# A change to a kernel

A Trainium2 kernel in raw Bass. Each change is traced through the code before it is run; then its result is given, and at the end why.

## The inputs

From the reference program:

~~~python
D_MODEL = 1024
BATCH = 1
SEQ = 512
DEPTH = 1
N_HEADS = 16
HEAD_DIM = 64
N_KV = 4
HPG = N_HEADS // N_KV
ATTN_DIM = N_HEADS * HEAD_DIM
KV_DIM = N_KV * HEAD_DIM
CMP_BLOCK = 32
CMP_STRIDE = 16
CMP_HIDDEN = 256
SEL_BLOCK = 64
N_SEL = 16
WINDOW = 512
Q_BLOCK = 128
FORCE_BONUS = 1e4
LRU_WIDTH = 1024
LRU_BLOCKS = 16
LRU_BW = LRU_WIDTH // LRU_BLOCKS
CONV_W = 4
LRU_C = 8.0
D_FF = -(-8 * D_MODEL // 768) * 256
IN_DIM = ATTN_DIM + 6 * KV_DIM + 3 * N_HEADS + 2 * LRU_WIDTH + 2 * D_MODEL
EPS = 1e-6
DEPTH_2 = 2
GRID_W = 64
ROPE_THETA = 10000.0
NEG_INF = -1e30
N_GROUPS = 4
GROUP_WIDTH = D_MODEL // N_GROUPS
MIX_WIDTH = N_GROUPS * GROUP_WIDTH
D_FF_2 = 256 * ((8 * D_MODEL // 3 + 255) // 256)
NA_HEAD_DIM = 64
NA_HEADS = GROUP_WIDTH // NA_HEAD_DIM
NA_KH = 8
NA_KW = 16
MLA_HEADS = 4
MLA_V = GROUP_WIDTH // MLA_HEADS
MLA_NOPE = 64
MLA_ROPE = 32
MLA_Q_RANK = D_MODEL // 4
MLA_KV_RANK = D_MODEL // 8
DIFF_HEADS = 4
DIFF_V = GROUP_WIDTH // DIFF_HEADS
def setup_inputs(seed=0):
    out = dict(first_inputs(seed))
    for name, value in second_inputs(seed + 1).items():
        if name != "x":
            out[name + "_2"] = value
    return out
def setup_inputs(seed=0):
    import zlib
    import numpy as np
    out = dict(_drawn_inputs(seed))
    spreads = {}
    factors = {'norm1_g': 4.44,
     'q_norm_g': 8.0,
     'k_norm_g': 8.0,
     'cmp_pos_k': 8.0,
     'cmp_b1_k': 8.0,
     'cmp_b2_k': 8.0,
     'cmp_b1_v': 6.263,
     'cmp_b2_v': 3.48,
     'lru_ba': 8.0,
     'lru_bi': 8.0,
     'norm2_g': 3.509,
     'na_q_norm_2': 4.889,
     'na_k_norm_2': 4.862,
     'mla_q_lat_norm_2': 4.467,
     'mla_q_norm_2': 5.121,
     'mla_k_norm_2': 4.423,
     'diff_q_norm_2': 5.297,
     'diff_k_norm_2': 7.058,
     'diff_subln_2': 2.979,
     'gqa_q_norm_2': 6.218,
     'gqa_k_norm_2': 5.61,
     'ffn2_norm_2': 2.892,
     't5_bias_2': 3.555,
     'na_rpb_2': 4.652}
    for name, (base, spread) in spreads.items():
        noise = np.random.default_rng([zlib.crc32(name.encode()), seed]).standard_normal(out[name].shape)
        drawn = base * np.exp(spread * noise) if base else spread * noise
        out[name] = __import__('jax').numpy.asarray(drawn.astype(out[name].dtype))
    for name, factor in factors.items():
        out[name] = (out[name] * factor).astype(out[name].dtype)
    return out
~~~

## The kernel

This version passes the check below. Parts that the changes do not touch are left out, as marked.

~~~python
from contextlib import ExitStack
import math
import numpy as np
import concourse.bass as bass
from concourse import mybir
F32 = mybir.dt.float32
F32R = mybir.dt.float32r
ACT = mybir.ActivationFunctionType
ALU = mybir.AluOpType
AX = mybir.AxisListType
P = 128
T = 512
# ... lines 13 to 21 left out
NH, NG, HPG, HD = 16, 4, 4, 64
ATT = NH * HD
KV = NG * HD
CMP_L, CMP_S, CMP_H = 32, 16, 256
# ... lines 26 to 42 left out
MQ, MKV, MN, MR = 256, 128, 64, 32
MD = MN + MR
# ... lines 45 to 48 left out
        self.sem, self.total, self.base = sem, 0, 0
    def up(self, times=1, by=1):
        self.total += times * by
        return self.sem, by
    def at(self, n):
        return self.sem, n + self.base
# ... lines 55 to 59 left out
    rows, at = {}, [0, 0]
    def add(t, name, n):
        rows[name] = (t, at[t])
# ... lines 63 to 86 left out
NORM1_HEADS = 32
# ... lines 88 to 91 left out
PAD = 3
def window(table, i, rows=P):
    return table[0:rows, i:i + 1 + PAD, :].rearrange("p i h -> p (i h)")
def constants():
# ... lines 96 to 100 left out
    def head_tables(chunks, heads, dims):
        into = np.zeros((P, len(chunks) + PAD, heads), f)
        back = np.zeros((P, len(chunks), P), f)
        for i, (rows, h0) in enumerate(chunks):
# ... lines 105 to 111 left out
    into, back = np.zeros((P, 8 + PAD, 32), f), np.zeros((P, 8, P), f)
# ... lines 113 to 138 left out
    large = exact + (np.log(np.maximum(n, 1).astype(f) / f(exact)) / f(math.log(MAXDIST / exact))
                     * f(half - exact)).astype(np.int32)
    bucket = np.where(rel > 0, half, 0) + np.where(n < exact, n, np.minimum(large, half - 1))
    c["onehot"] = (np.arange(BUCKETS)[:, None] == bucket[None, :]).astype(f)
    def angles(pos, dim):
        inv = np.exp(f(-math.log(10000.0)) * np.arange(0, dim, 2, dtype=f) / f(dim)).astype(f)
        return pos.astype(f)[None, :] * inv[:, None]
    tok = np.arange(T)
    a = np.zeros((P, T), f)
    a[64:96] = np.tile(angles(tok, MR), (2, 1))
    c["mlacos"], c["mlasin"] = np.cos(a).astype(f), np.sin(a).astype(f)
# ... lines 150 to 164 stand in the diff
def plan_weights(k, w):
    plan = []
# ... lines 167 to 170 left out
    def halves(m, col_a, col_b):
        def view(h):
            return lambda s: s.rearrange("p (c m) -> p c m", c=KC)[:, :, 64 * h:64 * h + 64]
        unit((view(0), m[:, :, col_a:col_a + 64]), (view(1), m[:, :, col_b:col_b + 64]))
# ... lines 175 to 291 left out
def first_unit(k, pe, first):
    sem, total = first
# ... lines 294 to 303 left out
    def _(pe):
        pe.drain().then_inc(k.pe_finished.sem, 1)
        for other in ("scalar", "vector", "gpsimd") if pe_waits else ():
            pe.wait_ge(done[other], n)
    @k.block.scalar
    def _(act):
        act.drain().then_inc(k.act_finished.sem, 1)
        for other in ("tensor", "vector", "gpsimd"):
            act.wait_ge(done[other], n)
    @k.block.vector
    def _(dve):
        dve.drain().then_inc(k.dve_finished.sem, 1)
        for other in ("tensor", "scalar", "gpsimd"):
            dve.wait_ge(done[other], n)
    @k.block.gpsimd
    def _(pool):
        pool.drain().then_inc(k.pool_finished.sem, 1)
        for other in ("tensor", "scalar", "vector"):
            pool.wait_ge(done[other], n)
    stage(k)
def update(k, make, write, written, gain, units=0, close=None):
# ... lines 325 to 329 left out
    def _(pe):
        for j in range(KC):
            make(pe, j)
# ... lines 333 to 403 left out
def add_product(k, hi, lo, kcs, scale, ready, order=None):
    nc, n0, c0, per = k.nc, k.unit, k.chunk, len(kcs)
    sem, total = ready.all()
# ... lines 407 to 410 left out
        at = 0
# ... lines 412 to 425 left out
def ffn(k, scale, gain, closed=None, close=None, out=None):
# ... lines 427 to 429 left out
        def sb(name, shape, dt=F32):
            return mem.enter_context(nc.sbuf_tensor(k.name(name), shape, dt))
        uhi, ulo = sb("uhi", [P, FC, T], F32R), sb("ulo", [P, FC, T], F32R)
        gate, up, th = sb("gate", [P, 2, T]), sb("up", [P, 2, T]), sb("th", [P, 2, T])
        n0, c0, loops = k.unit, k.chunk, FC // 2
        bank = [k.bank[(c0 + u) % 4] for u in range(4)]
# ... lines 436 to 515 left out
    bank = lambda c: k.bank[(c0 + c) % 4]
# ... lines 517 to 618 left out
    k.nc.tensor.matmul(k.bank[5 - i % 2][0:item["rows"], :], back[:, item["norm"], 0:item["rows"]],
                       parts[:, :], start=True, stop=True).then_inc(*k.spread_done.up())
# ... lines 621 to 626 left out
        for e, src in enumerate(chunk["turn"][b:b + 4]):
# ... lines 628 to 631 left out
def copy_tiles(k, act, chunk):
    for b in range(0, len(chunk["turn"]), 4):
# ... lines 634 to 637 left out
        src = k.bank[6 + j % 2][:, :].rearrange("p (e c) -> p e c", e=4)[:, :, 0:width]
        if "heads" in chunk:
            src = src.rearrange("p e (h d) -> p e h d", h=chunk["heads"])
        k.nc.scalar.copy(chunk["tiles"][:, b:b + 4], src).then_inc(k.tiles_copied.sem, 1)
def head_scales(k, rn, parts, heads):
# ... lines 643 to 645 left out
    def _(act):
        act.wait_ge(*used)
        nc.scalar.activation(rn[0:heads, :], k.bank[4][0:heads, :], ACT.Sqrt, bias=k.eps[0:heads, 0:1])\
            .then_inc(*k.std_ready.up())
    ready = k.std_ready.all()
    @k.block.vector
    def _(dve):
        dve.wait_ge(*ready)
        nc.vector.reciprocal(rn[0:heads, :], rn[0:heads, :]).then_inc(*k.rn_ready.up())
    inverted = k.rn_ready.all()
    @k.block.scalar
    def _(act):
        act.wait_ge(*inverted)
        nc.scalar.copy(parts[0:heads, :], rn[0:heads, :]).then_inc(*k.rn_split.up())
    high = k.rn_split.all()
    @k.block.vector
    def _(dve):
# ... lines 663 to 674 stand in the diff
        def spread(i):
            if i >= 2:
                pe.wait_ge(*k.xn_done.at(i - 1))
            spread_scale(k, items[i], i, back, parts)
        spread(0)
# ... lines 680 to 742 stand in the diff
    sb = lambda name, shape: mem.enter_context(nc.sbuf_tensor(k.name(name), shape, F32))
    prob, probT = sb("prob", [P, 2, T]), sb("probT", [P, 3, T])
# ... lines 745 to 747 left out
    n, ahead, back, late = len(steps), 4, 2, 7
# ... lines 749 to 753 left out
    def _(pe):
        def scores(t):
            if t >= 4:
                pe.wait_ge(*(k.exp_done if steps[t - 4]["bias"] is None else k.low_done).at(t - 3))
# ... lines 758 to 762 left out
            last.then_inc(*k.qk_done.up())
        def turn(t):
            pe.wait_ge(*k.exp_done.at(t + 1))
            if t >= 2:
                pe.wait_ge(*k.pt_copied.at(t - 1))
# ... lines 768 to 858 left out
    def _(pool):
        for a, g in enumerate(adds):
            pool.wait_ge(*k.o_read.at(g + 1))
            if a >= 1:
                pool.wait_ge(*k.o_added.at(a))
            out = groups[g]["out"]
            nc.gpsimd.tensor_tensor(out, out, part[:, a % 2, :].rearrange("p (t d) -> p t d", t=TB), ALU.add)\
                .then_inc(*k.o_added.up())
# ... lines 867 to 885 left out
def load_x(k, w, xtok, squares, start):
    nc = k.nc
    plan_landings(k, k.plan)
    rows, gain = start
    group = lambda i: slice(2 * i * P, 2 * (i + 1) * P)
    @k.block.vector
    def _(dve):
        nc.vector.memset(k.eps[:, :], EPS)
        nc.vector.memset(k.vecrows[:, :, :], 0.0).then_inc(*k.vec_zeroed.up())
        nc.vector.memset(k.rpbpad[:, :], 0.0).then_inc(*k.small_ready.up())
    @k.block.scalar
    def _(act):
        act.dma_start(k.ident[:, :], k.consts["ident"]).then_inc(*k.start_landed.up(by=16))
        act.dma_start(rows[:, :], bass.AP(w["norm1_g"].tensor, w["norm1_g"].offset, [[P, KC], [1, P]]))\
            .then_inc(*k.start_landed.up(by=16))
        act.dma_start(k.ones[:, :], k.consts["ones"]).then_inc(*k.ones_landed.up(by=16))
    def load_group(i):
        @k.block.sync
        def _(sp):
            sp.dma_start(xtok[:, :, group(i)], w["x"][0].rearrange("(b p) c -> p b c", p=P)[:, :, group(i)])\
                .then_inc(k.x_landed[i], 16)
# ... lines 907 to 925 left out
    def _(act):
        def copy(j):
            act.wait_ge(*k.x_turned.at(j + 1))
            nc.scalar.copy(k.xT[:, j, :], k.bank[4 + j % 4][:, :]).then_inc(*k.x_odd.up())
# ... lines 930 to 954 left out
    def _(dve):
        def copy(j):
            dve.wait_ge(*k.x_turned.at(j + 1))
            nc.vector.tensor_copy(k.xT[:, j, :], k.bank[4 + j % 4][:, :]).then_inc(*k.x_new.up())
# ... lines 959 to 1032 left out
    def _(pool):
        pool.wait_ge(k.small_ready.sem, 2)
        pool.dma_start(k.na_dram, k.rpbpad[:, :]).then_inc(k.tables_out, 16)
        pool.wait_ge(k.t5_ready.sem, 2)
        pool.dma_start(k.t5_dram, k.t5row[0:4, :]).then_inc(k.tables_out, 16)
def vector(k, name, row=0):
    t, at = k.rows[name]
    return k.vec[:, t, at + row:P]
def first_block(k, w):
    nc = k.nc
    with ExitStack() as block_mem:
        def sb(name, shape, dt=F32, mem=block_mem, side=None):
            return mem.enter_context(nc.sbuf_tensor(k.name(name), shape, dt, side=side))
        with ExitStack() as att_mem:
# ... lines 1047 to 1054 left out
            with ExitStack() as scale_mem:
                ssb = lambda name, shape, dt=F32: sb(name, shape, dt, scale_mem, "right")
                back = ssb("back1", [P, 12, P], F32R)
                scales = ssb("rn1", [NORM1_HEADS, T]), ssb("rparts1", [P, T], F32R)
# ... lines 1059 to 1087 left out
                def _(pool):
                    pool.dma_start(bias[:, :, :], k.consts["cmpbias"]).then_inc(*k.stage_landed.up(by=16))
                    pool.dma_start(mask[:, :, :], k.consts["cmpmask"]).then_inc(*k.stage_landed.up(by=16))
                    pool.dma_start(dist[:, :], k.consts["dist"]).then_inc(*k.stage_landed.up(by=16))
# ... lines 1092 to 1113 left out
def first_projection(k, mem, otok, kT, vals, gates, dhi, dlo, back, scales):
    nc = k.nc
    sb = lambda name, shape: mem.enter_context(nc.sbuf_tensor(k.name(name), shape, F32))
    into, tmp, both = sb("into1", [P, 12 + PAD, NORM1_HEADS]), sb("proj", [P, 2, T]), sb("both", [P, 2, CMP_S, 32])
    @k.block.gpsimd
    def _(pool):
        for b in range(2):
            pool.memset(vals[b][:, :, :, HD], 1.0).then_inc(*k.q_zero.up())
        pool.dma_start(into[:, :, :], k.consts["into1"]).then_inc(*k.stage_landed.up(by=16))
        pool.dma_start(back[:, :, :], k.consts["back1"].bitcast(F32R)).then_inc(*k.stage_landed.up(by=16))
    k.stage_ready = k.stage_landed.all()
    pos, swapped = [vector(k, "cmp_pos_k"), vector(k, "cmp_pos_v")], sb("swapped", [P, 2, 16])
    @k.block.vector
    def _(dve):
        nc.vector.memset(scales[1][2 * NORM1_HEADS:P, :].bitcast(F32), 0.0).then_inc(*k.parts_zeroed.up())
        for b in range(2):
            for e in range(2):
                nc.vector.tensor_copy(swapped[64 * e:64 * e + 64, b, :], pos[b][64 - 64 * e:P - 64 * e, 0:16])\
                    .then_inc(*k.small_ready.up())
        dve.wait_ge(*k.small_ready.all())
# ... lines 1134 to 1140 left out
        chunks.append(dict(rows=P, dest=raw_queries(otok, c), norm=c))
# ... lines 1142 to 1147 left out
    chunks.append(dict(rows=3 * NH, dest=tmp[0:3 * NH, 0, :], turn_rows=(0, 3 * NH),
                       turn=[tmp[0:3 * NH, 0, i * P:(i + 1) * P] for i in range(TB)], tiles=gates[:, :, :]))
    project(k, chunks, into, NORM1_HEADS)
    head_scales(k, *scales, NORM1_HEADS)
def first_norms(k, otok, q, kT, back, scales):
    nc = k.nc
    gain = k.std[:, 0:1]
    @k.block.vector
    def _(dve):
        nc.vector.tensor_scalar(gain, vector(k, "q_norm_g")[:, 0:1], -HD ** -0.5, None, ALU.mult)\
            .then_inc(*k.small_ready.up())
        dve.wait_ge(*k.small_ready.all())
# ... lines 1160 to 1166 stand in the diff
    dve.wait_ge(*k.q_high.all())
    k.nc.vector.tensor_tensor(stacked[HD - rows.start:P - rows.start, h % 2, :], q[rows, c, :],
                              stacked[rows, h % 2, :].bitcast(F32), ALU.subtract).then_inc(*k.q_parts.up())
def key_parts(k, dve, kT, keys, g, b):
    rows, _ = query_rows(HPG * g)
    halves = (rows, slice(HD - rows.start, P - rows.start))
    src, hi, lo = kT[rows, 2 * b + g // 2, :], keys[:, g % 2, b, 0, :], keys[:, g % 2, b, 1, :]
    for to in halves:
        last = k.nc.vector.tensor_copy(hi[to], src)
    last.then_inc(*k.k_high.up())
    dve.wait_ge(*k.k_high.all())
    for to in halves:
# ... lines 1179 to 1182 left out
    def _(dve):
        for b in range(2):
            key_parts(k, dve, kT, keys, 0, b)
            head_parts(k, dve, q, stacked, b)
def causal_attention(k, mem, q, dist, kT, vals, gates, otok, stacked, keys):
    nc = k.nc
    sb = lambda name, shape, dt=F32: mem.enter_context(nc.sbuf_tensor(k.name(name), shape, dt))
# ... lines 1190 to 1223 left out
    bank = lambda c: k.bank[4 + c % 4]
# ... lines 1225 to 1240 left out
    def _(act):
        for c in range(KC):
            act.wait_ge(*k.side_turned.at(c + 1))
            nc.scalar.copy(hi[:, c, :], bank(c)[:, :]).then_inc(*k.side_hi.up())
    @k.block.vector
    def _(dve):
        for c in range(KC):
            dve.wait_ge(*k.side_hi.at(c + 1))
            nc.vector.tensor_tensor(lo[:, c, :], bank(c)[:, :], hi[:, c, :].bitcast(F32), ALU.subtract)\
                .then_inc(*k.side_lo.up())
def spread(ap, n, at=None):
# ... lines 1252 to 1256 left out
    sb = lambda name, shape, dt=F32: mem.enter_context(nc.sbuf_tensor(k.name(name), shape, dt))
# ... lines 1258 to 1380 left out
    sb = lambda name, shape: mem.enter_context(nc.sbuf_tensor(k.name(name), shape, F32))
# ... lines 1382 to 1464 left out
        sb = lambda name, shape, dt=F32: mem.enter_context(nc.sbuf_tensor(k.name(name), shape, dt))
# ... lines 1466 to 1472 left out
        bank = lambda c, e: k.bank[(c0 + 2 * c + e) % 4]
        @k.block.gpsimd
        def _(pool):
            pool.memset(wg[:, :, :, :], 0.0).then_inc(*k.wg_zero.up())
            pool.wait_ge(*k.wg_zero.all())
            for g, name in enumerate(("lru_wa", "lru_wi")):
                src = w[name][0].rearrange("(c h) i j -> h i c j", h=2)
                for h in range(2):
                    pool.dma_start(wg[64 * h:64 * h + 64, g, :, 64 * h:64 * h + 64], src[h])\
                        .then_inc(*k.stage_landed.up(by=16))
# ... lines 1483 to 1610 left out
def merge(k, ahi, alo, lhi, llo):
    nc = k.nc
    with ExitStack() as mem:
        sb = lambda name, shape, dt=F32: mem.enter_context(nc.sbuf_tensor(k.name(name), shape, dt))
# ... lines 1615 to 1617 left out
        sem, total = k.side_lo.all()
        bank = lambda e: k.bank[(c0 + e) % 4]
# ... lines 1620 to 1665 left out
def mix(k, w, l):
    nc = k.nc
    stage(k)
    with ExitStack() as out_mem:
        def sb(name, shape, dt=F32, mem=out_mem, side=None):
            return mem.enter_context(nc.sbuf_tensor(k.name(name), shape, dt, side=side))
        with ExitStack() as qk:
            qsb = lambda name, shape: sb(name, shape, F32, qk)
            with ExitStack() as lat_mem:
                lat_parts = [sb(n, [P, 3, T], F32R, lat_mem) for n in ("lat_hi", "lat_lo")]
# ... lines 1676 to 1679 left out
            lam, gain = qsb("lam", [P, P + 8]), qsb("gain", [P, 4])
# ... lines 1681 to 1694 left out
def mixers(k, mem, l, near, latent, diff, shared, parted, lam, ytok):
# ... lines 1696 to 1708 left out
    def _(sp):
        for done in (k.pe_finished, k.act_finished, k.dve_finished, k.pool_finished):
            sp.wait_ge(done.sem, k.phase)
        sp.wait_ge(k.tables_out, 32)
        sp.dma_start(mask, k.consts["namask"]).then_inc(*k.offsets_landed.up(by=16))
        for a in range(8):
            src = bass.AP(k.na_dram.tensor, (l * 60 + a) * 64, [[1, 16], [15 * 64, 4], [1, T]])
            sp.dma_start(wide[16 * a:16 * a + 16, :, :, :].rearrange("p h r j -> p h (r j)"), src)\
                .then_inc(*k.offsets_landed.up(by=16))
# ... lines 1718 to 1732 left out
    na_ready = k.na_ready.all()
    zeroed = [k.slot_zeroed.at(s + 1) for s in range(2)]
    @k.block.gpsimd
    def _(pool):
        pool.wait_ge(*na_ready)
        for s in range(2):
            pool.wait_ge(*k.qk_done.at(ends[2 + s]))
            if s:
                pool.wait_ge(*k.slot_zeroed.at(s))
            r = 64 * (1 - s)
            pool.memset(k.hhi[r:r + 64, 4 * s:4 * s + 4, :].bitcast(F32), 0.0).then_inc(*k.slot_zeroed.up())
        pool.wait_ge(*k.slot_zeroed.at(2))
# ... lines 1745 to 1750 left out
    def _(sp):
        for u in range(10, 14):
# ... lines 1753 to 1756 left out
            for m in range(2):
                r = 64 * (v % 2) + 32 * m
                for i in range(4):
                    to = slot[u % 2][2 * m][32 * i:32 * i + 32].bitcast(F32)
                    sp.dma_start(to, (lo if i % 2 else hi)[r:r + 32]).then_inc(k.stacked[u % 2], 16)
                for i in range(4):
                    to = slot[u % 2][2 * m + 1][32 * i:32 * i + 32].bitcast(F32)
# ... lines 1764 to 1766 left out
    def splits(dve, t):
        def parts(trios, done):
# ... lines 1769 to 1826 left out
    for h in range(4):
        heads = []
# ... lines 1829 to 1889 left out
    def _(act):
        act.wait_ge(*k.y_sums.at(7))
        nc.scalar.activation(k.ms[:, :, 2:6], k.ms[:, :, 2:6], ACT.Sqrt, scale=1.0 / HD, bias=k.eps[:, 0:1])\
            .then_inc(*k.y_root.up())
# ... lines 1894 to 1898 left out
def mixer_inputs(k, w, l, near, latent, diff, shared, lat_parts, lam, gain, sb):
    nc = k.nc
    (qA, kA, vA), (qB, kB, vB), (qC, kC, vC), (qD, kD, vD) = near, latent, diff, shared
    KR, UQ, UKV, VALUES, UNITS = 7, 8, 9, 17, 22
# ... lines 1903 to 1909 stand in the diff
    n0, c0, t0 = k.unit, k.chunk, k.turns
    bank = lambda c: k.bank[(c0 + c) % 4]
    chunk = lambda u: u if u < UQ else u + 6
    @k.block.gpsimd
    def _(pool):
        pool.dma_start(into[:, :, :], k.consts["into2"]).then_inc(*k.into_landed.up(by=16))
        for v in (vB, vD):
            pool.memset(v[:, :, :, HD], 1.0).then_inc(*k.q_zero.up())
# ... lines 1918 to 1930 stand in the diff
            14: qC[:, 1, T - 1::-1], 15: kC[:, 0, :], 16: kC[:, 1, :]}
    dest.update({u: vtmp[:, (u - VALUES) % 2, :] for u in range(VALUES + 2, UNITS)})
    dest[VALUES + 4] = vtmp[:, 0, :]
    gathered = [t.rearrange("p c t -> p (c t)") for t in (vtmp, qraw)]
    latent_tiles = [qB[0:MD, h, T - 1::-1] for h in range(4)] + [kB[0:MD, h, :] for h in range(4)]
    latent_values = [t[64:P] for t in (vtmp[:, 0, :], vtmp[:, 1, :], tmp[:, 0, :], tmp[:, 1, :])]
# ... lines 1937 to 1943 left out
    roots, inverses, parts = {7: 0, 15: 1, 21: 2, 35: 3}, {7: 0, 19: 1, 21: 2, 35: 3}, {8: 0, 20: 1, 22: 2, 36: 3}
    def item(norm, tile, by, rope=False, rows=P):
        return dict(norm=norm, tile=tile[0:rows], gain=by[0:rows], rope=rope, rows=rows)
    lat_gain = lambda name, row: vector(k, name, row)[:, 0:1]
    items = [item(11 + i, qB[:, i, :], lat_gain("mla_q_lat_norm_2", 2 * l + i)) for i in range(2)]
    items += [item(13, qB[:, 2, :], lat_gain("mla_kv_lat_norm_2", l))]
    items += [item(i, qraw[:, i, :], gain[:, 0:1]) for i in range(2)]
    items += [item(2 + i, kA[:, i, :], one("na_k_norm_2")) for i in range(2)]
    items += [item(h, latent_tiles[h], gain[:, 3:4] if h < 4 else one("mla_k_norm_2"), True, MD) for h in range(8)]
    items += [item(8 + i, dest[10 + i], gain[:, 2:3], True) for i in range(2)]
    items += [item(10, kD[:, :], one("gqa_k_norm_2"), True)]
    items += [item(4 + i, dest[13 + i], gain[:, 1:2]) for i in range(2)]
    items += [item(6 + i, kC[:, i, :], one("diff_k_norm_2")) for i in range(2)]
    spreads = {9 + i: i for i in range(3)}
    spreads.update({21 + i: 3 + i for i in range(12)})
# ... lines 1959 to 1964 stand in the diff
    for h in range(4):
        turns[20 + h] = (h, blocks(latent_values[h]), vB[:, :, h, 0:HD], (k.vt_copied, h + 1))
# ... lines 1967 to 1972 left out
    freed = {17: (k.tiles_turned.sem, t0 + 2), 18: k.reordered.at(2), 19: (k.tiles_turned.sem, t0 + 6),
# ... lines 1974 to 1993 stand in the diff
                if i == 0:
                    pe.wait_ge(*tables_ready)
                    pe.wait_ge(*k.parts_zeroed.at(2))
                if i in firsts:
                    pe.wait_ge(*k.rn_ready.at(2 * g + 2))
                if i:
                    pe.wait_ge(*k.xn_done.at(i))
                table = backm if g == 2 else back
                nc.tensor.matmul(spread_bank[0:it["rows"], :], table[:, it["norm"], 0:it["rows"]], scales[g % 2][:, :],
                                 start=True, stop=True).then_inc(*k.spread_done.up())
            for i in sums.get(s, ()):
# ... lines 2005 to 2009 left out
                if i == firsts[2]:
                    pe.wait_ge(*tables_ready)
# ... lines 2012 to 2065 left out
    def _(act):
# ... lines 2067 to 2070 left out
        for s in range(2 * UNITS + 1):
# ... lines 2072 to 2077 left out
            if s in (18, 19):
                for h in (2 * (s - 18), 2 * (s - 18) + 1):
                    act.wait_ge(*latent_done(4 + h))
                    nc.scalar.copy(latent_values[h], bank(UKV + 3 + h)[64:P, :]).then_inc(*k.vt_copied.up())
# ... lines 2082 to 2085 left out
            if s in roots:
                g = roots[s]
                act.wait_ge(*k.sq_used.at(lasts[g] + 1))
                if g:
                    act.wait_ge(*k.rn_ready.at(2 * g))
# ... lines 2091 to 2093 left out
            if s in parts:
                g = parts[s]
                act.wait_ge(*k.rn_ready.at(2 * g + 1))
                nc.scalar.copy(scales[g % 2][0:NORM2_HEADS, :], rn[0:NORM2_HEADS, :]).then_inc(*k.rn_split.up())
            if s in spreads and spreads[s] < 3:
                i = spreads[s]
                act.wait_ge(*k.xn_done.at(i + 1))
                nc.scalar.copy(lat_hi[:, i, :], qB[:, i, :]).then_inc(*k.lat_hi.up())
            if s in spreads and spreads[s] in (3, 4):
                c = spreads[s] - 3
                act.wait_ge(*k.xn_done.at(3 + c + 1))
# ... lines 2105 to 2110 stand in the diff
                src = turn_bank[:, :].rearrange("p (e c) -> p e c", e=4)
                if j < 4:
# ... lines 2113 to 2117 left out
                nc.scalar.copy(tiles, src).then_inc(k.tiles_copied.sem, 1)
# ... lines 2119 to 2122 left out
    def _(dve):
        for i, (name, dim) in enumerate((("na_q_norm_2", 64), ("diff_q_norm_2", 32), ("gqa_q_norm_2", 64),
                                         ("mla_q_norm_2", MD))):
            nc.vector.tensor_scalar(gain[:, i:i + 1], one(name), -float(dim) ** -0.5, None, ALU.mult)\
                .then_inc(*k.small_ready.up())
        for rparts in scales:
            nc.vector.memset(rparts[2 * NORM2_HEADS:P, :].bitcast(F32), 0.0).then_inc(*k.parts_zeroed.up())
        dve.wait_ge(*k.small_ready.all())
        dve.wait_ge(*k.rinv_ready.all())
        for s in range(2 * UNITS + 1):
# ... lines 2133 to 2135 left out
            if end and u not in (UQ, UKV):
# ... lines 2137 to 2143 left out
                elif u in (VALUES, VALUES + 1):
                    for cb, at in enumerate(starts):
                        to = gathered[u - VALUES][:, 256 * cb:256 * cb + 256]
# ... lines 2147 to 2161 left out
            if s - 1 in spreads and spreads[s - 1] < 3:
                i = spreads[s - 1]
                dve.wait_ge(*k.lat_hi.at(i + 1))
                nc.vector.tensor_tensor(lat_lo[:, i, :], qB[:, i, :], lat_hi[:, i, :].bitcast(F32), ALU.subtract)\
                    .then_inc(*k.lat_lo.up())
            if s in spreads:
                i = spreads[s]
                it = items[i]
                rows, out = it["rows"], it["tile"]
                if it["rope"]:
                    r = i - 7
                    out = tmp[0:rows, r % 2, :]
                    if r < 2:
                        dve.wait_ge(k.tiles_turned.sem, t0 + r + 3)
                    else:
                        dve.wait_ge(*k.rope_out.at(r - 1))
                dve.wait_ge(*k.spread_done.at(i + 1))
                nc.vector.scalar_tensor_tensor(out=out, in0=it["tile"], scalar=it["gain"], in1=spread_bank[0:rows, :],
# ... lines 2180 to 2196 stand in the diff
                nc.vector.reciprocal(rn[0:NORM2_HEADS, :], rn[0:NORM2_HEADS, :]).then_inc(*k.rn_ready.up())
            if s in parts:
                g = parts[s]
                rparts = scales[g % 2]
                dve.wait_ge(*k.rn_split.at(g + 1))
                nc.vector.tensor_tensor(rparts[NORM2_HEADS:2 * NORM2_HEADS, :], rn[0:NORM2_HEADS, :],
                                        rparts[0:NORM2_HEADS, :].bitcast(F32), ALU.subtract).then_inc(*k.rn_ready.up())
            if s == 2 * UNITS:
                for x, to in ((qB, 0), (kB, 2)):
                    nc.vector.tensor_copy(k.hhi[0:MD, to, :], x[0:MD, 0, :]).then_inc(*k.latent_hi.up())
# ... lines 2207 to 2215 left out
            if s == 43:
                dve.wait_ge(*k.lam_exp.at(1))
                nc.vector.tensor_tensor(s_lam(4), s_lam(3), s_lam(2), ALU.subtract).then_inc(*k.lam_dot.up())
# ... lines 2219 to 2221 left out
    def _(pool):
        def cosine(r):
            rows, out = rope(r)["rows"], rope(r)["tile"]
            pool.wait_ge(*k.xn_done.at(7 + r + 1))
            nc.gpsimd.tensor_tensor(out, tmp[0:rows, r % 2, :], cos[0:rows, :], ALU.mult).then_inc(*k.rope_cos.up())
        pool.wait_ge(k.units_done.sem, n0 + UKV + 1)
        for v in (vA, vC):
            pool.memset(v[:, :, :, HD], 1.0).then_inc(*k.q_zero.up())
        pool.wait_ge(*tables_ready)
        for r in range(8):
# ... lines 2232 to 2238 stand in the diff
            cosine(r)
    k.unit += UNITS
# ... lines 2241 to 2245 left out
def turn_outputs(k, l, ytok, yhi, ylo):
# ... lines 2247 to 2260 left out
    def _(pe):
        for i, c in enumerate(Y_ORDER):
            pe.wait_ge(*k.y_normed.at(i // 2 + 1))
            if i >= 4:
                pe.wait_ge(*(k.pt_copied.at(80 - 1 + i % 4) if i < 6 else k.o_read.at(19 + i - 6)))
            for u in range(TB):
                last = nc.tensor.transpose(banks[i][:, u * P:(u + 1) * P], ytok[:, u, c * P:(c + 1) * P], k.ident[:, :])
            last.then_inc(*k.side_turned.up())
    @k.block.scalar
    def _(act):
        for i, c in enumerate(Y_ORDER):
            src, hi = views(i, yhi)
            act.wait_ge(*k.side_turned.at(i + 1))
            nc.scalar.activation(hi, src, ACT.Identity, scale=gains[c]).then_inc(*k.side_hi.up())
# ... lines 2275 to 2290 left out
    bank = lambda j: k.bank[5 + j % 3][:, :]
# ... lines 2292 to 2367 left out
    def _(sp):
        for j in (0, 4, 1, 2, 5, 3):
            sp.wait_ge(*(k.out_dve.at(j + 1) if j < 4 else k.out_pool.at(j - 3)))
            sp.dma_start(columns(out, j), blocks(tiles[j])).then_inc(k.x_stored, 16)
        sp.wait_ge(k.x_stored, 16 * KC)
    k.unit += KC * per
def columns(out, j):
    return out[0].rearrange("(b p) c -> p b c", p=P)[:, :, j * P:(j + 1) * P]
# ... lines 2376 to 2382 stand in the diff
lru_gates lru_tanh lru_exp lru_root lru_out lru_link sp_ready sp_exp merge_tanh merge_sum parted part_hi latent_split offsets_landed slot_zeroed padded keys_split y_sq y_sums y_root y_link
y_normed lam_dot lam_exp""".split()
def build(nc, w, consts, out):
    with ExitStack() as ctx:
        sb = lambda n, shape, dt=F32: ctx.enter_context(nc.sbuf_tensor(n, shape, dt))
        sem = lambda n: ctx.enter_context(nc.semaphore(n))
        k = Kernel()
        k.nc, k.consts = nc, consts
        k.signals = [Signal(sem(n)) for n in SIGNALS]
        (k.hi_split, k.lo_split, k.units_done, k.acc_read, k.pe_finished, k.act_finished, k.dve_finished,
# ... lines 2393 to 2399 stand in the diff
         k.kraw_ready, k.ksq_ready, k.kroot_ready, k.kinv_ready, k.cs_done, k.cs_biased, k.cs_ready, k.cexp_done,
         k.cp_ready, k.cp_turned, k.cp_copied, k.co_done, k.co_copied, k.cs_link, k.side_turned, k.side_hi, k.side_lo,
# ... lines 2402 to 2418 left out
            k.names += 1
            return f"{n}_{k.names}"
# ... lines 2421 to 2426 stand in the diff
        k.bank = [ctx.enter_context(nc.psum_tensor(f"bank{i}", [P, T], F32)) for i in range(8)]
        k.xT = sb("xT", [P, KC, T])
# ... lines 2429 to 2438 left out
        k.block = ctx.enter_context(nc.Block())
        k.plan = plan_weights(k, w)
        k.rows, _ = vector_rows()
# ... lines 2442 to 2445 left out
        def _(dve):
            nc.vector.tensor_tensor(both[:, :], vector(k, "final_norm_2")[:, 0:KC],
                                    vector(k, "ffn1_norm_2", KC)[:, 0:KC], ALU.mult).then_inc(*k.small_ready.up())
# ... lines 2449 to 2454 left out
def load_tables(k, w):
    nc = k.nc
    loads = []
    for n, (t, at) in k.rows.items():
        src = w[n]
        flat = src.rearrange(" ".join("abcd"[:len(src.shape)]) + " -> (" + " ".join("abcd"[:len(src.shape)]) + ")")
        total = flat.shape[0]
# ... lines 2462 to 2479 left out
    def _(sp):
        sp.wait_ge(*k.vec_zeroed.at(1))
        for dst, src in loads[0::2]:
            sp.dma_start(dst, src).then_inc(k.vec_landed, 16)
    @k.block.gpsimd
    def _(pool):
        pool.wait_ge(*k.vec_zeroed.at(1))
        for dst, src in loads[1::2]:
            pool.dma_start(dst, src).then_inc(k.vec_landed_too, 16)
# ... lines 2489 to 2511 left out
~~~

## The check

Each version is built for the chip and then run in the instruction-level simulator with its race detector on. The run must end, and the outputs must be finite and agree with the reference within bounds. A version can fail by a data race, a semaphore race, a deadlock, NaN or inf, wrong values, a read of memory that it has not written, or a refusal by the build. The simulator fills memory that was never written with NaN and refuses most reads of bytes that still belong to an earlier tile.

## Change 1, to the kernel above

~~~diff
--- before.py
+++ after.py
@@ -150,15 +150,8 @@
     row, col = angles(tok // GRID, 32), angles(tok % GRID, 32)
     g = np.tile(np.concatenate([row, row, col, col]), (2, 1))
     c["gqacos"], c["gqasin"] = np.cos(g).astype(f), np.sin(g).astype(f)
-    def rotate(starts):
-        m = np.zeros((P, P), f)
-        for s in starts:
-            for i in range(16):
-                m[s + 16 + i, s + i] = -1.0
-                m[s + i, s + 16 + i] = 1.0
-        return m
-    c["mlarot"] = rotate([64])
-    c["gqarot"] = rotate([0, 32, 64, 96])
+    sign = np.tile(np.repeat(np.array([-1.0, 1.0], f), 16), 4)[:, None]
+    c["mlasin"], c["gqasin"] = c["mlasin"] * sign, c["gqasin"] * sign
     return c
 def rows_by_chunk(w):
     return w.rearrange("(c p) n -> p c n", p=P)
@@ -663,12 +656,10 @@
         dve.wait_ge(*high)
         nc.vector.tensor_tensor(parts[heads:2 * heads, :], rn[0:heads, :], parts[0:heads, :].bitcast(F32),
                                 ALU.subtract).then_inc(*k.rn_ready.up())
-def normalize(k, items, back, parts, heads, tmp=None):
+def normalize(k, items, back, parts):
     nc = k.nc
     stage(k)
     n = len(items)
-    ropes = [i for i in range(n) if "rope" in items[i]]
-    splits = [i for i in range(n) if "split" in items[i]]
     @k.block.tensor
     def _(pe):
         pe.wait_ge(*k.rn_ready.all())
@@ -680,63 +671,13 @@
         for i in range(n):
             if i + 1 < n:
                 spread(i + 1)
-            if i in ropes:
-                r, it = ropes.index(i), items[i]
-                pe.wait_ge(*k.xn_done.at(i + 1))
-                if r >= 1:
-                    pe.wait_ge(*k.rope_sin.at(r))
-                nc.tensor.matmul(k.bank[7][0:it["rows"], :], it["rope"][0][0:it["rows"], 0:it["rows"]],
-                                 tmp[0:it["rows"], r % 2, :], start=True, stop=True).then_inc(*k.rot_done.up())
-    @k.block.scalar
-    def _(act):
-        for i in range(n):
-            it = items[i]
-            if "split" in it:
-                act.wait_ge(*k.xn_done.at(i + 1))
-                nc.scalar.copy(it["split"][0], it["out"]).then_inc(*k.lat_hi.up())
     @k.block.vector
     def _(dve):
-        def rope(i):
-            r, rows, sin = ropes.index(i), items[i]["rows"], items[i]["rope"][2]
-            if r >= 1:
-                dve.wait_ge(*k.rope_out.at(r))
-            dve.wait_ge(*k.rot_done.at(r + 1))
-            nc.vector.tensor_tensor(tmp[0:rows, 2, :], k.bank[7][0:rows, :], sin[0:rows, :], ALU.mult)\
-                .then_inc(*k.rope_sin.up())
-            dve.wait_ge(*k.rope_sin.at(r + 1))
-            dve.wait_ge(*k.rope_cos.at(r + 1))
-            nc.vector.tensor_tensor(items[i]["out"], tmp[0:rows, 2, :], tmp[0:rows, 3, :], ALU.add)\
-                .then_inc(*k.rope_out.up())
-        for i in range(n):
-            it = items[i]
-            rows = it["rows"]
+        for i, it in enumerate(items):
             dve.wait_ge(*k.spread_done.at(i + 1))
-            out = it["out"]
-            if i in ropes:
-                r = ropes.index(i)
-                out = tmp[0:rows, r % 2, :]
-                if r >= 2:
-                    dve.wait_ge(*k.rope_out.at(r - 1))
-            nc.vector.scalar_tensor_tensor(out=out, in0=it["src"], scalar=it["gain"], in1=k.bank[5 - i % 2][0:rows, :],
-                                           op0=ALU.mult, op1=ALU.mult).then_inc(*k.xn_done.up())
-            if i - 1 in ropes:
-                rope(i - 1)
-            if "split" in it:
-                s = splits.index(i)
-                dve.wait_ge(*k.lat_hi.at(s + 1))
-                nc.vector.tensor_tensor(it["split"][1], it["out"], it["split"][0].bitcast(F32), ALU.subtract)\
-                    .then_inc(*k.lat_lo.up())
-        if n - 1 in ropes:
-            rope(n - 1)
-    @k.block.gpsimd
-    def _(pool):
-        for r, i in enumerate(ropes):
-            rows = items[i]["rows"]
-            pool.wait_ge(*k.xn_done.at(i + 1))
-            if r >= 1:
-                pool.wait_ge(*k.rope_out.at(r))
-            nc.gpsimd.tensor_tensor(tmp[0:rows, 3, :], tmp[0:rows, r % 2, :], items[i]["rope"][1][0:rows, :], ALU.mult)\
-                .then_inc(*k.rope_cos.up())
+            nc.vector.scalar_tensor_tensor(out=it["out"], in0=it["src"], scalar=it["gain"],
+                                           in1=k.bank[5 - i % 2][0:it["rows"], :], op0=ALU.mult, op1=ALU.mult)\
+                .then_inc(*k.xn_done.up())
 def attention(k, groups, mem, builds=(), bias_ready=None, ready=None, splits=None, on_act=None):
     nc = k.nc
     stage(k)
@@ -1160,7 +1101,7 @@
     items = [dict(norm=c, rows=P, src=raw_queries(otok, c), out=q[:, c, :], gain=gain) for c in range(KC)]
     items += [dict(norm=KC + c, rows=P, src=kT[:, c, :], out=kT[:, c, :],
                    gain=vector(k, "k_norm_g", 1 + c // 2)[:, 0:1]) for c in range(4)]
-    normalize(k, items, back, scales[1], NORM1_HEADS)
+    normalize(k, items, back, scales[1])
 def head_parts(k, dve, q, stacked, h):
     rows, c = query_rows(h)
     k.nc.vector.tensor_copy(stacked[rows, h % 2, :], q[rows, c, :]).then_inc(*k.q_high.up())
@@ -1903,7 +1844,7 @@
     into, back = sb("into2", [P, 14 + PAD, NORM2_HEADS]), sb("back2", [P, 14, P], F32R)
     intom, backm = sb("intom", [P, 8 + PAD, NORM2_HEADS]), sb("backm", [P, 8, P], F32R)
     scales = [sb("rparts", [P, T], F32R) for _ in range(2)]
-    cos, sin, rot = sb("cos", [P, T]), sb("sin", [P, T]), sb("rot", [P, P])
+    cos, sin, swapped = sb("cos", [P, T]), sb("sin", [P, T]), sb("swapped", [P, 2, T])
     qraw, vtmp, tmp = sb("qraw", [P, 2, T]), sb("vtmp", [P, 2, T]), sb("ntmp", [P, 3, T])
     (lat_hi, lat_lo), rn = lat_parts, k.std
     stage(k)
@@ -1918,13 +1859,13 @@
         pool.dma_start(back[:, :, :], k.consts["back2"].bitcast(F32R)).then_inc(*k.stage_landed.up(by=16))
         pool.dma_start(intom[:, :, :], k.consts["intom"]).then_inc(*k.stage_landed.up(by=16))
         pool.dma_start(backm[:, :, :], k.consts["backm"].bitcast(F32R)).then_inc(*k.stage_landed.up(by=16))
-        for tile, name in ((cos, "mlacos"), (sin, "mlasin"), (rot, "mlarot")):
+        for tile, name in ((cos, "mlacos"), (sin, "mlasin")):
             pool.dma_start(tile[:, :], k.consts[name]).then_inc(*k.stage_landed.up(by=16))
         lp = w["diff_lambda_2"]
         pool.dma_start(lam[:, 0:P], bass.AP(lp.tensor, lp.offset + l * P, [[0, P], [1, P]]))\
             .then_inc(*k.stage_landed.up(by=16))
     into_ready, tables_ready = k.into_landed.all(), k.stage_landed.all()
-    gqa_ready = (k.stage_landed.sem, k.stage_landed.total + 48)
+    gqa_ready = (k.stage_landed.sem, k.stage_landed.total + 32)
     ones_done = (k.q_zero.sem, k.q_zero.total + 2)
     dest = {0: qB[:, 0, :], 1: qB[:, 1, :], 2: qB[:, 2, :], 3: qraw[:, 0, :], 4: qraw[:, 1, :], 5: kA[:, 0, :],
             6: kA[:, 1, :], 10: qD[:, 0, T - 1::-1], 11: qD[:, 1, T - 1::-1], 12: kD[:, :], 13: qC[:, 0, T - 1::-1],
@@ -1959,6 +1900,11 @@
     spreads.update({37 + i: 15 + i for i in range(7)})
     rotations = {s + 1: i - 7 for s, i in spreads.items() if items[i]["rope"]}
     rope = lambda r: items[7 + r]
+    turned_rows = lambda r: slice(64, MD) if r < 8 else slice(0, P)
+    halves = lambda r: [(at, at + 16 - 32 * h) for at, h in
+                        ((at, at // 16 % 2) for at in range(turned_rows(r).start, turned_rows(r).stop, 16))]
+    swaps = [k.swap_loads[r % 2] + sum(16 * len(halves(i)) for i in range(r % 2, r + 1, 2)) for r in range(11)]
+    k.swap_loads = [swaps[10], swaps[9]]
     by_row = lambda ap, j: ap.rearrange("p (r j) -> p r j", j=j)
     starts = [min(max(16 * cb - 8, 0), GRID - 32) for cb in range(4)]
     turns, blocks = {}, lambda tile: [tile[:, t * P:(t + 1) * P] for t in range(TB)]
@@ -1974,20 +1920,10 @@
              20: (k.tiles_turned.sem, t0 + 6), 21: (k.tiles_turned.sem, t0 + 9)}
     latent_done = lambda i: k.lat_done.at(i + 1 - i // 4) if i % 4 < 3 else (k.units_done.sem, n0 + UQ + i // 4 + 1)
     s_lam = lambda i, n=1: lam[:, P + i:P + i + n]
-    rotated, spread_bank, sums_bank, turn_bank = k.bank[6], k.bank[5], k.bank[4], k.bank[7]
+    spread_bank, sums_bank, turn_bank = k.bank[5], k.bank[4], k.bank[7]
     @k.block.tensor
     def _(pe):
         def slot(s):
-            if s in rotations:
-                r = rotations[s]
-                rows = rope(r)["rows"]
-                pe.wait_ge(*k.xn_done.at(7 + r + 1))
-                if r >= 1:
-                    pe.wait_ge(*k.rope_sin.at(r))
-                if r == 8:
-                    pe.wait_ge(*gqa_ready)
-                nc.tensor.matmul(rotated[0:rows, :], rot[0:rows, 0:rows], tmp[0:rows, r % 2, :], start=True, stop=True)\
-                    .then_inc(*k.rot_done.up())
             if s in spreads:
                 i = spreads[s]
                 it, g = items[i], group(i)
@@ -2105,6 +2041,14 @@
                 by_tile = qA[:, c, :].rearrange("p (b r j) -> p r b j", b=4, r=ROWS)[:, 7::-1, 3::-1, 15::-1]
                 nc.scalar.copy(by_tile, qraw[:, c, :].rearrange("p (r b j) -> p r b j", b=4, r=ROWS))\
                     .then_inc(*k.reordered.up())
+            if s in spreads and items[spreads[s]]["rope"]:
+                r = spreads[s] - 7
+                act.wait_ge(*k.xn_done.at(7 + r + 1))
+                if r >= 2:
+                    act.wait_ge(*k.rope_out.at(r - 1))
+                for to, at in halves(r):
+                    act.dma_start(swapped[to:to + 16, r % 2, :], tmp[at:at + 16, r % 2, :])\
+                       .then_inc(k.swap_landed[r % 2], 16)
             if s in turns:
                 j, _, tiles, _ = turns[s]
                 act.wait_ge(k.tiles_turned.sem, t0 + j + 1)
@@ -2180,17 +2124,18 @@
                                                op0=ALU.mult, op1=ALU.mult).then_inc(*k.xn_done.up())
             if s in rotations:
                 r = rotations[s]
-                rows, out = rope(r)["rows"], rope(r)["tile"]
-                if r >= 1:
-                    dve.wait_ge(*k.rope_out.at(r))
+                rows, out = turned_rows(r), rope(r)["tile"]
+                if r == 0:
+                    dve.wait_ge(*tables_ready)
                 if r == 8:
                     dve.wait_ge(*gqa_ready)
-                dve.wait_ge(*k.rot_done.at(r + 1))
-                nc.vector.tensor_tensor(tmp[0:rows, 2, :], rotated[0:rows, :], sin[0:rows, :], ALU.mult)\
+                dve.wait_ge(k.swap_landed[r % 2], swaps[r])
+                nc.vector.tensor_tensor(swapped[rows, r % 2, :], swapped[rows, r % 2, :], sin[rows, :], ALU.mult)\
                     .then_inc(*k.rope_sin.up())
                 dve.wait_ge(*k.rope_sin.at(r + 1))
                 dve.wait_ge(*k.rope_cos.at(r + 1))
-                nc.vector.tensor_tensor(out, out, tmp[0:rows, 2, :], ALU.add).then_inc(*k.rope_out.up())
+                nc.vector.tensor_tensor(out[rows], out[rows], swapped[rows, r % 2, :], ALU.add)\
+                    .then_inc(*k.rope_out.up())
             if s in inverses:
                 g = inverses[s]
                 dve.wait_ge(*k.std_ready.at(g + 1))
@@ -2232,7 +2177,7 @@
             cosine(r)
         pool.wait_ge(*k.rope_out.at(8))
         pool.wait_ge(*k.rope_cos.at(8))
-        for tile, name in ((cos, "gqacos"), (sin, "gqasin"), (rot, "gqarot")):
+        for tile, name in ((cos, "gqacos"), (sin, "gqasin")):
             pool.dma_start(tile[:, :], k.consts[name]).then_inc(*k.stage_landed.up(by=16))
         pool.wait_ge(*gqa_ready)
         for r in range(8, 11):
@@ -2376,7 +2321,7 @@
 SIGNALS = """hi_split lo_split units_done acc_read pe_finished act_finished dve_finished pool_finished x_new x_turned x_copied h_hi
 h_lo sq_ready sq_used ssum_done std_ready rinv_ready tanh_ready silu_ready u_ready u_hi u_lo vec_zeroed vec_turned vec_ready
 t5_done t5_ready stage_landed both_ready dup_hi dup_lo gathered tiles_turned tiles_copied rn_ready rn_split xn_done spread_done rope_cos
-rot_done rope_sin rope_out reordered lat_hi lat_lo lat_done small_ready q_zero na_ready qk_done exp_done p_turned pt_copied
+rope_sin rope_out reordered lat_hi lat_lo lat_done small_ready q_zero na_ready qk_done exp_done p_turned pt_copied
 pv_done o_read o_added factor_used low_done scale_ready bias_ready hid_done hid_turned hidT_ready rep_zero rep_ready cmp_zero gate_tanh z_ready
 hid_ready gelu_act gelu_dve gelu_link cmp_k cmp_v kraw_ready ksq_ready kroot_ready kinv_ready cs_done cs_biased
 cs_ready cexp_done cp_ready cp_turned cp_copied co_done co_copied cs_link side_turned side_hi side_lo wg_zero xc_ready
@@ -2393,7 +2338,7 @@
          k.pool_finished, k.x_new, k.x_turned, k.x_copied, k.h_hi, k.h_lo, k.sq_ready, k.sq_used, k.ssum_done, k.std_ready,
          k.rinv_ready, k.tanh_ready, k.silu_ready, k.u_ready, k.u_hi, k.u_lo, k.vec_zeroed, k.vec_turned, k.vec_ready,
          k.t5_done, k.t5_ready, k.stage_landed, k.both_ready, k.dup_hi, k.dup_lo, k.gathered, k.tiles_turned, k.tiles_copied,
-         k.rn_ready, k.rn_split, k.xn_done, k.spread_done, k.rope_cos, k.rot_done, k.rope_sin, k.rope_out, k.reordered, k.lat_hi,
+         k.rn_ready, k.rn_split, k.xn_done, k.spread_done, k.rope_cos, k.rope_sin, k.rope_out, k.reordered, k.lat_hi,
          k.lat_lo, k.lat_done, k.small_ready, k.q_zero, k.na_ready, k.qk_done, k.exp_done, k.p_turned, k.pt_copied, k.pv_done,
          k.o_read, k.o_added, k.factor_used, k.low_done, k.scale_ready, k.bias_ready, k.hid_done, k.hid_turned, k.hidT_ready, k.rep_zero, k.rep_ready, k.cmp_zero,
          k.gate_tanh, k.z_ready, k.hid_ready, k.gelu_act, k.gelu_dve, k.gelu_link, k.cmp_k, k.cmp_v,
@@ -2421,6 +2366,7 @@
         k.name = name
         k.raw_landed = [sem(f"raw_landed{i}") for i in range(RING)]
         k.stacked, k.slot_loads = [sem(f"stacked{i}") for i in range(2)], [0, 0]
+        k.swap_landed, k.swap_loads = [sem(f"swap_landed{i}") for i in range(2)], [0, 0]
         k.x_landed = [sem(f"x_landed{i}") for i in range(TB)]
         k.vec_landed, k.vec_landed_too, k.tables_out, k.x_stored = \
             (sem(n) for n in ("vec_landed", "vec_landed_too", "tables_out", "x_stored"))
~~~

### Trace

1. The diff, in order.
 - `constants`: drops `mlarot` and `gqarot`; multiplies `mlasin` and `gqasin` by a per-row `sign`.
 - `normalize`: loses the rope and split branches and the parameters `heads` and `tmp`; the call in `first_norms` follows.
 - `mixer_inputs`, allocations: `rot` [P,P] becomes `swapped` [P,2,T].
 - Table loads: three become two, `gqa_ready` +48 becomes +32, and so does the later gqa reload.
 - New `turned_rows`, `halves`, `swaps`, `k.swap_loads`; `rotated` (bank 6) goes.
 - PE: the rotation matmul goes, with its waits on `xn_done`, `rope_sin` and `gqa_ready`.
 - ACT: DMAs from `tmp` to `swapped`, counted on `k.swap_landed`.
 - DVE: multiplies `swapped` by `sin` in place and adds it to `out[rows]`.
 - `SIGNALS` and the tuple lose `rot_done`; two semaphores are added.

2. Is the arithmetic the same? The old matmul gives out[s+i] = -in[s+16+i] and out[s+16+i] = in[s+i]. In `halves`, at=64 has h = 64//16%2 = 0 and source 80; at=80 has h = 1 and source 80+16-32 = 64. `sign` repeats -1 for 16 rows and +1 for 16, four times: row 64 is -1, row 80 is +1. That matches. For gqa, at=0,16,...,112 gives pairs (0,16),(16,0),(32,48) and so on, the old starts 0, 32, 64, 96. `sign` is [128,1] in f, so the product stays float32. For MLA, rows 0:64 of the angle table are zero, so the sine is zero there and skipping those rows changes nothing; the cosine still covers rows 0:96 on Pool.

3. `normalize`. `first_norms` builds items with keys norm, rows, src, out and gain only, so `ropes` and `splits` were empty and the removed code issued nothing. PE keeps `xn_done.at(i - 1)` for i >= 2, which protects bank `5 - i % 2` from item i-2. The printed code has one caller, and its new arguments match.

4. Slots. `spreads` maps 21..32 to items 3..14 and 37..43 to 15..21. Ropes r=0..7 are items 7..14 in slots 25..32; r=8,9,10 are items 15..17 in slots 37..39. `rotations` places them one slot later: 26..33 and 38..40.

5. Semaphore counts. r<8 has 2 halves (32); r>=8 has 8 (128). `swaps` on the even semaphore: 32, 64, 96, 128, then r=8 256, r=10 384. Odd: 32, 64, 96, 128, then r=9 256. Issue in ACT: `then_inc(k.swap_landed[r % 2], 16)` per half, the same totals. The second layer starts from `[swaps[10], swaps[9]]`, and nothing printed clears these semaphores. Can increments of r+2 satisfy the wait of r? ACT issues r+2 only after `rope_out.at(r + 1)`, that is after rope r has finished, itself behind its `swap_landed` wait. The count waited for is the full sum of everything issued by then, which is the condition the Trainium skill's DMA page sets for landed data.

6. Is `tmp` valid while DMA reads it? The write is `scalar_tensor_tensor` to `tmp[0:rows, r % 2, :]`, incrementing `xn_done`; ACT waits `xn_done.at(7 + r + 1)`, the count after item 7+r. All source rows, 64:96 or 0:128, are in the written range. The next writer is rope r+2, behind `rope_out.at(r + 1)`: rope r's addition follows both its swap wait and `rope_cos.at(r + 1)`. So neither the DMA read nor Pool's read can be overtaken. For r<2 the older user of `tmp` is `latent_values`, held by `tiles_turned` t0+3 and t0+4, unchanged.

7. Is `swapped` safe to overwrite? For r=2, ACT waits `rope_out.at(1)`, rope 0 complete, including its read of `swapped[.., 0]`. Middle trip r=8: `rope_out.at(7)`, rope 6 complete. Last trip r=10: `rope_out.at(9)`, rope 8 complete. The first use, r=0 or 1, is behind the preceding `handover(k, pe_waits=False)`. DVE reads the multiplied result after `rope_sin.at(r + 1)`, needed because the engine's own order is no data fence; the wait is there. The old `rope_out.at(r)` guarded the single `tmp[:, 2]`, which no printed line uses now.

8. Tables. Formerly the PE wait on `tables_ready` preceded the sine read through `rot_done`. DVE now waits `tables_ready` at r=0 and `gqa_ready` at r=8. Pool reloads after `rope_out.at(8)` and `rope_cos.at(8)`, so readers of the MLA `sin` and `cos` are done. Two DMAs give 32, and `gqa_ready` asks for total+32. No PE read of a table is left there.

9. Could the new ACT wait close a cycle? Slot 25: ACT waits for xn of item 7. DVE needs `spread_done` from PE slot 25, and PE needs `xn_done` of item 6. The rotation for r=0 comes on DVE in slot 26, after ACT's DMA in slot 25. Slot 27: ACT needs rope 0 from DVE slot 26, which needs the DMA of slot 25 and Pool's cosine 0, which needs xn, the tables and PE's unit `UKV`. Slot 37: PE needs `rn_ready.at(8)`, from parts in slot 36. Slot 39: ACT needs rope 8 from DVE slot 38, which needs `gqa_ready`, which needs rope 7 from slot 33. Everything points to earlier slots or to xn of the same slot. The printed ACT copy for `turns` sits after the swap; PE can wait for it only at its next turn. Lines at the slot heads are left out; none printed contradicts this.

10. Operand rules. `swapped[64:96]`, `sin[64:96]` and `out[64:96]` start on the same quadrant; r>=8 starts at 0. So the Trainium skill's warning about VectorE inputs in different quadrants does not apply. The in-place multiply has identical patterns. Each DMA moves 16 contiguous 2 KiB rows with dim 0 as partitions, from the ACT queue, without cast. Destination rows are disjoint.

11. Removed waits on DVE. `hhi` copies `qB` and `kB` head 0, ropes 0 and 4; spread r=6 waits `rope_out.at(5)`, and r=10 waits `rope_out.at(9)`, so ropes 0..8 are seen. DVE no longer waits for rope 9's `rope_out` in this function, but its wait for `rope_sin.at(11)` follows rope 9's addition. Whether a left-out DVE line reads `qD[:, 1]` ahead of that wait cannot be seen; none is printed.

12. Space and names. `swapped` takes 4096 bytes per partition against 512 for `rot`, 3584 more; the total cannot be formed from the printed lines. `k.name` makes the second "swapped" unique. `rot_done` leaves both lists, keeping the tuple aligned. The semaphores grow by one net.

13. Weighing. No printed line leaves an unordered access, an unmet count or a changed value. The riskiest new access is the ACT DMA into `swapped[r % 2]` out of a reused `tmp` slot; `act.wait_ge(*k.rope_out.at(r - 1))` and the full `swaps[r]` wait close it. What remains is the 3.5 KiB growth and hidden uses of removed names. The forecast is a pass.

Verdict before the run: it passes the check (chance of passing: 80 in 100).

### Result

The version passed the check. It also gave the right result on a Trainium2 chip.

## Why change 1 passed

A near version failed with a semaphore race:

~~~text
SemaphoreRace: Activation (I-10983) increments semaphore 140:rot_done from 32 to 48 and is not ordered after DVE (I-11220)'s wait for it >= 32, which can be met by Activation (I-10977) (incremented it to 16), Activation (I-10978) (incremented it to 32) and also by Activation (I-10978) (incremented it to 32) and this update: on hardware the wait may pass after either.
~~~

From that version to this one (the hunks that bear on the fault; 5 others are left out):

~~~diff
--- before.py
+++ after.py
@@ -1956,6 +1904,6 @@
     halves = lambda r: [(at, at + 16 - 32 * h) for at, h in
                         ((at, at // 16 % 2) for at in range(turned_rows(r).start, turned_rows(r).stop, 16))]
-    swaps_landed = np.cumsum([0] + [16 * len(halves(r)) for r in range(11)])
-    swap_landed = lambda r: k.rot_done.at(int(swaps_landed[r + 1]))
+    swaps = [k.swap_loads[r % 2] + sum(16 * len(halves(i)) for i in range(r % 2, r + 1, 2)) for r in range(11)]
+    k.swap_loads = [swaps[10], swaps[9]]
     by_row = lambda ap, j: ap.rearrange("p (r j) -> p r j", j=j)
     starts = [min(max(16 * cb - 8, 0), GRID - 32) for cb in range(4)]
@@ -2101,5 +2049,5 @@
                 for to, at in halves(r):
                     act.dma_start(swapped[to:to + 16, r % 2, :], tmp[at:at + 16, r % 2, :])\
-                       .then_inc(*k.rot_done.up(by=16))
+                       .then_inc(k.swap_landed[r % 2], 16)
             if s in turns:
                 j, _, tiles, _ = turns[s]
@@ -2182,5 +2130,5 @@
                 if r == 8:
                     dve.wait_ge(*gqa_ready)
-                dve.wait_ge(*swap_landed(r))
+                dve.wait_ge(k.swap_landed[r % 2], swaps[r])
                 nc.vector.tensor_tensor(swapped[rows, r % 2, :], swapped[rows, r % 2, :], sin[rows, :], ALU.mult)\
                     .then_inc(*k.rope_sin.up())
@@ -2419,4 +2367,5 @@
         k.raw_landed = [sem(f"raw_landed{i}") for i in range(RING)]
         k.stacked, k.slot_loads = [sem(f"stacked{i}") for i in range(2)], [0, 0]
+        k.swap_landed, k.swap_loads = [sem(f"swap_landed{i}") for i in range(2)], [0, 0]
         k.x_landed = [sem(f"x_landed{i}") for i in range(TB)]
         k.vec_landed, k.vec_landed_too, k.tables_out, k.x_stored = \
~~~

ACT may issue the two DMAs of rope r=1 while DVE still waits for those of r=0: `if r >= 2: act.wait_ge(*k.rope_out.at(r - 1))` holds nothing back for r=0 and r=1, and later leaves two ropes in flight.

The near version counted every swap on `k.rot_done`. The message shows it: DVE's wait for 32 can be met by Activation I-10977 and I-10978, while I-10983 raises the count from 32 to 48 unordered with that wait. By the counts, the first two are likely r=0's two halves and I-10983 r=1's first. The DMA page gives the chip's reason: a DMA's engines post their increments separately, so a later DMA's early increments can fill an earlier one's count. Its rule is one semaphore per in-flight slot; no chip run of the near version is shown.

Here `.then_inc(k.swap_landed[r % 2], 16)` gives each slot its own semaphore. Rope r+2, the next on that semaphore, is issued only after `rope_out.at(r + 1)`, when rope r's addition is done, hence its swap wait passed. `dve.wait_ge(k.swap_landed[r % 2], swaps[r])` therefore asks for everything issued on it: 32, 64, 96, 128, 256, 384 on the even one and 32, 64, 96, 128, 256 on the odd. `k.swap_loads` carries the base into the second layer.

The trace in hindsight. The forecast was right. Step 5 decided it: it asked whether r+2 could satisfy r's wait and closed that with the `rope_out` wait and per-parity totals. It did not spell out that r and r+1 overlap, which is what makes the two semaphores necessary. Step 12 could not form the space total, and the result settles that the build accepts the added 3584 bytes. Steps 9 and 11 left doubts on unprinted lines, the slot heads and a possible DVE read of `qD[:, 1]`; the simulator pass found no deadlock or race there, and the chip run gave the right result.

To carry over. When a DMA replaces a compute step between double-buffered slots, check whether the next slot's DMA can be issued before the earlier slot's wait has passed and before all the increments which that wait counts have come; if so, give each slot its own semaphore, with reuse held behind the slot's last reader, or hold the next slot's DMA behind that wait.
